# A change to a kernel

A Trainium2 kernel in raw Bass. Each change is traced through the code before it is run; then its result is given, and at the end why.

## The inputs

From the reference program:

~~~python
D_MODEL = 1024
BATCH = 1
SEQ = 2048
DEPTH = 1
DEC_BATCH = 8
DEC_SEQ = 8
PAST_LEN = 4096
PAGE_SIZE = 128
HD = 64
N_ATT_HEADS = D_MODEL // 128
ATT_WIDTH = N_ATT_HEADS * HD
MLSTM_HEADS = 4
MLSTM_WIDTH = D_MODEL - ATT_WIDTH
MLSTM_HD = MLSTM_WIDTH // MLSTM_HEADS
ROT_DIM = HD // 4
ROPE_THETA = 500000.0
DILATED = ((128, 1), (512, 4), (2048, 16))
MAX_WINDOW = 2048
BLOCK = 128
CONV_W = 4
CHUNK = 128
D_FF = 4 * D_MODEL
EPS = 1e-6
IN_SIZES = (ATT_WIDTH, ATT_WIDTH, ATT_WIDTH, 2 * MLSTM_WIDTH, MLSTM_WIDTH, MLSTM_WIDTH, 2 * MLSTM_HEADS)
IN_COLS = sum(IN_SIZES)
IN_SPLITS = tuple(int(s) for s in np.cumsum(IN_SIZES)[:-1])
kernel_name = 'dilated_swa_mlstm_hybrid_step'
_drawn_inputs = setup_inputs
def setup_inputs(seed: int = 0) -> dict:
    key = jax.random.key(seed)
    ks = jax.random.split(key, 20)
    nrm = jax.random.normal
    wb = min(MAX_WINDOW, PAST_LEN)
    f_bias = jnp.linspace(3.0, 6.0, MLSTM_HEADS, dtype=jnp.float32)[None, :] + 0.1 * nrm(ks[9], (DEPTH, MLSTM_HEADS))
    i_bias = 0.1 * nrm(ks[10], (DEPTH, MLSTM_HEADS))
    return {
        'x_prompt': nrm(ks[0], (BATCH, SEQ, D_MODEL), jnp.float32),
        'x_sample': nrm(ks[1], (DEC_BATCH, DEC_SEQ, D_MODEL), jnp.float32),
        'cache_win_k': nrm(ks[2], (DEPTH, DEC_BATCH, wb, N_ATT_HEADS, HD), jnp.float32),
        'cache_win_v': nrm(ks[3], (DEPTH, DEC_BATCH, wb, N_ATT_HEADS, HD), jnp.float32),
        'state_conv': nrm(ks[4], (DEPTH, DEC_BATCH, CONV_W - 1, 2 * MLSTM_WIDTH), jnp.float32),
        'state_C': 0.2 * nrm(ks[5], (DEPTH, DEC_BATCH, MLSTM_HEADS, MLSTM_HD, MLSTM_HD), jnp.float32),
        'state_n': 0.2 * nrm(ks[6], (DEPTH, DEC_BATCH, MLSTM_HEADS, MLSTM_HD), jnp.float32),
        'state_m': jax.random.uniform(ks[7], (DEPTH, DEC_BATCH, MLSTM_HEADS), jnp.float32, 0.0, 4.0),
        'norm1_g': 1.0 + 0.01 * nrm(ks[8], (DEPTH, D_MODEL)),
        'w_in': nrm(ks[11], (DEPTH, D_MODEL, IN_COLS)) * D_MODEL ** -0.5,
        'b_gate': jnp.concatenate([i_bias, f_bias], axis=-1),
        'w_conv': nrm(ks[12], (DEPTH, CONV_W, 2 * MLSTM_WIDTH)) * CONV_W ** -0.5,
        'b_conv': 0.01 * nrm(ks[13], (DEPTH, 2 * MLSTM_WIDTH)),
        'mh_norm_g': 1.0 + 0.01 * nrm(ks[14], (DEPTH, MLSTM_WIDTH)),
        'w_out': nrm(ks[15], (DEPTH, D_MODEL, D_MODEL)) * D_MODEL ** -0.5,
        'norm2_g': 1.0 + 0.01 * nrm(ks[16], (DEPTH, D_MODEL)),
        'w_up': nrm(ks[17], (DEPTH, D_MODEL, D_FF)) * D_MODEL ** -0.5,
        'w_down': nrm(ks[18], (DEPTH, D_FF, D_MODEL)) * D_FF ** -0.5,
        'norm_f_g': 1.0 + 0.01 * nrm(ks[19], (D_MODEL,)),
    }
def setup_inputs(seed=0):
    import zlib
    import numpy as np
    out = dict(_drawn_inputs(seed))
    spreads = {}
    factors = {'norm1_g': 2.942,
     'mh_norm_g': 45.689,
     'norm2_g': 32.355,
     'norm_f_g': 32.677,
     'b_conv': 8.0}
    for name, (base, spread) in spreads.items():
        noise = np.random.default_rng([zlib.crc32(name.encode()), seed]).standard_normal(out[name].shape)
        drawn = base * np.exp(spread * noise) if base else spread * noise
        out[name] = __import__('jax').numpy.asarray(drawn.astype(out[name].dtype))
    for name, factor in factors.items():
        out[name] = (out[name] * factor).astype(out[name].dtype)
    return out
~~~

## The kernel

This version passes the check below. Parts that the changes do not touch are left out, as marked.

~~~python
import numpy as np
import concourse.bass as bass
from concourse import mybir
from contextlib import ExitStack
F32 = mybir.dt.float32
F32R = mybir.dt.float32r
BF16 = mybir.dt.bfloat16
ALU = mybir.AluOpType
ACT = mybir.ActivationFunctionType
AX = mybir.AxisListType
P = 128
D = 1024
KC = D // P
SEQ = 2048
DEC_B, DEC_T = 8, 8
# ... lines 16 to 19 left out
H, HD = 8, 64
# ... lines 21 to 38 left out
class Chain:
    def __init__(self, eng, sem):
        self.eng, self.sem, self.n, self.moved = eng, sem, 0, 0
    def mark(self, ins):
        ins.then_inc(self.sem, 1)
        self.n += 1
    def wait(self):
        self.eng.wait_ge(self.sem, self.n + self.moved)
    def link(self, ins):
        self.mark(ins)
        self.wait()
    def loop(self, trips, per):
        return _ChainLoop(self, trips, per)
class _ChainLoop:
    def __init__(self, chain, trips, per):
        self.chain, self.trips, self.per = chain, trips, per
# ... lines 55 to 58 left out
        self.chain.moved = i * self.per
# ... lines 60 to 63 left out
        self.chain.n = self.start + self.trips * self.per
        self.chain.moved = 0
        return self.fori.__exit__(*e)
class Norm:
    def __init__(self, nc, sem, tag, rows_of, xb, xn, small, gain, hi, lo, tr, ident):
        self.nc, self.rows_of, self.xb, self.xn, self.small, self.gain = nc, rows_of, xb, xn, small, gain
        self.hi, self.lo, self.tr, self.ident = hi, lo, tr, ident
        self.x_in = [sem(f"{tag}_x_in{s}") for s in range(2)]
        self.ssq, self.var, self.root, self.xn_ready, self.turned, self.hi_ready, self.lo_ready = (
            sem(f"{tag}_{n}") for n in ("ssq", "var", "root", "xn", "turned", "hi", "lo"))
    def load(self, sp, T, s, first):
        if not first:
            sp.wait_ge(self.xn_ready, T - 1)
        sp.dma_start(self.xb[:, s], self.rows_of(T)).then_inc(self.x_in[s], 16)
# ... lines 78 to 128 left out
    def sync_group(self, sp, n, between=None):
# ... lines 130 to 164 left out
    def pe_group(self, pe, n, after=None):
# ... lines 166 to 169 left out
def split_products(nc, out, pairs, last_inc=None, before=None, part=None):
    n = len(pairs)
    for k in part or range(n):
        ah, al, bh, bl = pairs[k]
        if before:
            before(k)
        nc.tensor.matmul(out, ah, bh, start=(k == 0), stop=False)
        nc.tensor.matmul(out, ah, bl, start=False, stop=False)
        ins = nc.tensor.matmul(out, al, bh, start=False, stop=(k == n - 1))
    if last_inc is not None and k == n - 1:
        ins.then_inc(last_inc, 1)
    return ins
# ... lines 182 to 188 left out
        ins = nc.tensor.matmul(out, a, bl, start=False, stop=(k == n - 1))
# ... lines 190 to 192 left out
def project(K):
    nc, sem = K.nc, K.sem
    GT0, GN = (0, 8), (8, 9)
    SPLIT = 8 * P
    W = KC * 512
    RAW_AT = 3 * W + 2 * D
    ACC_AT = RAW_AT + 2 * (4 + SPLIT)
    with ExitStack() as ctx:
        def sb(name, shape, dt=F32):
            return ctx.enter_context(nc.sbuf_tensor("p1_" + name, shape, dt))
# ... lines 203 to 207 left out
        w_hi = [sb("w_hi0", [P, KC, 512], F32R), front("w_hi1", W, [P, KC, 512], F32R)]
        w_lo = [sb("w_lo0", [P, KC, 512], F32R), front("w_lo1", 2 * W, [P, KC, 512], F32R)]
# ... lines 210 to 235 left out
        bank = [ctx.enter_context(nc.psum_tensor(f"p1_bank{i}", [P, 512], F32)) for i in range(8)]
        ident = K.ident
        wq_in, wt_in, hi_half, lo_half = sem("p1_wq_in"), sem("p1_wt_in"), sem("p1_hi_half"), sem("p1_lo_half")
        gain_in = sem("p1_gain_in")
        const_in, hi_ready, lo_ready = sem("p1_const_in"), sem("p1_w_hi"), sem("p1_w_lo")
# ... lines 241 to 249 left out
        xv = K.x.rearrange("(t p) d -> t p d", p=P)
# ... lines 251 to 330 left out
        def _(pool):
# ... lines 332 to 335 left out
            def lo(E, dst, hi, src):
                pool.wait_ge(hi_ready, E + 1)
                nc.gpsimd.tensor_tensor(dst, src, hi.bitcast(F32), ALU.subtract).then_inc(lo_ready, 1)
# ... lines 339 to 511 left out
        def _(dve):
# ... lines 513 to 515 left out
            def lo_first(g):
                dve.wait_ge(lo_ready, 13 * g + 8)
                for e, (rounded, split) in enumerate(((hi_half, lo_half), (hi_ready, lo_ready))):
                    dve.wait_ge(rounded, (5 * g + 1, 13 * g + 9)[e])
                    k = slice(4 * e, 4 * e + 4)
                    v.tensor_tensor(w_lo[0][:, k], w_raw[:, k], w_hi[0][:, k].bitcast(F32), ALU.subtract).then_inc(split, 1)
# ... lines 522 to 550 left out
            def tile_out(g, b, j, t, kind):
# ... lines 552 to 560 left out
                st = stage[:, slot].rearrange("p (h d) -> p h d", h=H)
# ... lines 562 to 625 left out
        def _(pe):
            pe.wait_ge(K.ident_ready, K.ident_value)
            def gates(g, q, part=None):
                at, w = GC[g][q], GW[g][q]
                stacked_products(nc, bank[GB[q]][0:LO_AT + 8, 0:w],
                                 [(wg[:, k], hT_hi[:, k, at:at + w], hT_lo[:, k, at:at + w]) for k in range(KC)],
                                 gate_mm, part=part)
# ... lines 633 to 662 left out
            def tokens(g, b, j, turn=False):
                n = GN[g]
                for t in range(n):
# ... lines 666 to 672 left out
                    def split(k):
                        if t == 0 and k in (0, 4):
                            pe.wait_ge((lo_half, lo_ready)[k // 4], b + (5 * g + 1, 13 * g + 9)[k // 4])
# ... lines 676 to 731 left out
        self.K, self.bank = K, bank
# ... lines 733 to 756 left out
        K, s, t = self.K, self.s, self.t
# ... lines 758 to 763 left out
        K, nc, s, t = self.K, self.K.nc, self.s, self.t
# ... lines 765 to 772 left out
        K, nc, s = self.K, self.K.nc, self.s
# ... lines 774 to 781 left out
        K, nc, s, t = self.K, self.K.nc, self.s, self.t
# ... lines 783 to 792 left out
        K, nc, s, t = self.K, self.K.nc, self.s, self.t
# ... lines 794 to 811 left out
        own = self.own = Chain(act, s["act_step"])
# ... lines 813 to 816 left out
        A, s, t, own = self.K.nc.scalar.activation, self.s, self.t, self.own
# ... lines 818 to 822 left out
        own.mark(A(self.WTI, self.MP, ACT.Exp, bias=self.NGT))
# ... lines 824 to 826 left out
        chain = self.chain = Chain(dve, s["own"])
# ... lines 828 to 834 left out
        s, chain = self.s, self.chain
# ... lines 836 to 840 left out
        s, t, chain = self.s, self.t, self.chain
# ... lines 842 to 851 left out
        K, s, RP = self.K, self.s, self.RP
# ... lines 853 to 920 left out
def mix_prompt(K):
    nc, sem = K.nc, K.sem
    HW = HD + 2
# ... lines 924 to 926 left out
    with ExitStack() as ctx:
        def sb(name, shape, dt=F32):
            return ctx.enter_context(nc.sbuf_tensor("mx_" + name, shape, dt))
# ... lines 930 to 942 left out
        part = [front(f"part{a}", 2, H, HW) for a in range(3)]
# ... lines 944 to 1126 left out
        def _(act):
# ... lines 1128 to 1142 left out
            def weights(m):
                act.wait_ge(s["arg"], m + 1)
                if m:
                    after(act, T.taken["S", m - 1, 0])
                for h in range(MH):
                    ins = A(wm[:, h], arg[:, h], ACT.Exp, bias=K.tab_p[:, 0, MH * m + h:MH * m + h + 1])
                ins.then_inc(s["wm"], 1)
# ... lines 1150 to 1224 left out
                    taken_out(v.tensor_tensor(scT[:], rot[T.bank(("S", m, 0))][:].rearrange("p (h t) -> p h t", h=MH), wm[:], ALU.mult))
# ... lines 1226 to 1273 left out
                    taken_out(v.tensor_copy(probsT[:, g % 2, 512:1024], rot[T.bank(("pt", g, 1))][:]))
# ... lines 1275 to 1281 left out
        def _(pe):
# ... lines 1283 to 1310 left out
            def turn(g):
                for i in range(2):
                    pe.wait_ge(s["exps"], 2 * g + i + 1)
                    group = ("pt", g, i)
                    out = open_group(group)
                    for k in range(4):
                        ins = tp(out[:, P * k:P * (k + 1)], probs[:, g % 2, 512 * i + P * k:512 * i + P * (k + 1)], K.ident[:])
                    made(ins)
# ... lines 1319 to 1371 left out
class OutHead:
    def __init__(self, K):
        place, sem = K.place, K.sem
        self.K = K
        self.w_hi = place("out_w_hi", 0, [P, KC, D], F32R)
        at = REC_AT
        self.w_raw = place("out_w_raw", at, [P, KC, D])
        self.w_lo = place("out_w_lo", at, [P, KC, D], F32R)
        self.pt = [place("out_pt0", at + 8192, [P, 3, H, HD + 2]), place("out_pt1", SHARED_AT, [P, 3, H, HD + 2])]
        ma0, mb0 = place("out_ma0", at + 9776, [P, AW]), place("out_mb0", at + 10288, [P, AW])
        self.st = place("out_st", at + 10800, [P, 2, 8, 3, H])
# ... lines 1383 to 1385 left out
        self.ma, self.mb = (ma0, ma1), (mb0, mb1)
        self.xt = [place(f"out_xt{q}", at + 512 + D * q, [P, D]) for q in range(3)]
        self.prod = place("out_prod", at + 3584, [P, 3, H, HD])
        self.mT_hi = place("out_mT_hi", at + 5120, [P, 2, KC, P], F32R)
        self.mT_lo = place("out_mT_lo", at + 7168, [P, 2, KC, P], F32R)
        self.xn = place("out_xn", at + 9216, [P, D])
        self.small = place("out_small", at + 10240, [P, 8])
        self.prod_first = place("out_prod_first", TOP, [P, 3, H, HD])
        self.xg = place("out_xg", TOP + 17408, [P, D])
        self.w_in = [sem(f"out_w_in{q}") for q in range(4)]
        self.w_hi_ready = [sem(f"out_w_hi{q}") for q in range(4)]
# ... lines 1397 to 1408 stand in the diff
    def rest(self, eng, engine, q):
        eng.wait_ge(self.w_hi_ready[q], 1)
        engine.tensor_tensor(self.w_lo[:, 2 * q:2 * q + 2], self.w_raw[:, 2 * q:2 * q + 2],
                             self.w_hi[:, 2 * q:2 * q + 2].bitcast(F32), ALU.subtract).then_inc(self.w_lo_ready[q], 1)
    def exp(self, act, t):
        act.wait_ge(self.shifted, t + 1)
        S = self.st[:, t % 2]
        self.K.nc.scalar.activation(S[:, 1], S[:, 1], ACT.Exp).then_inc(self.exps, 1)
    def shift(self, dve, chain, t):
        v, p = self.K.nc.vector, t % 2
        neg, S = self.pt[p][:, :, :, HD + 1], self.st[:, p]
        dve.wait_ge(self.tile_in[p], 32 * (t // 2) + 32)
# ... lines 1421 to 1436 stand in the diff
        chain.link(ins)
        chain.link(v.tensor_tensor(prod[:, 0], prod[:, 0], prod[:, 1], ALU.add))
        v.tensor_tensor(self.ma[p][:].rearrange("p (h d) -> p h d", h=H), prod[:, 0], prod[:, 2],
                        ALU.add).then_inc(self.mixed, 1)
        dve.wait_ge(self.mixed, t + 1)
class MlpHead:
    def __init__(self, K):
        place, sem = K.place, K.sem
# ... lines 1445 to 1483 left out
class Turns:
# ... lines 1485 to 1500 left out
    def turned(self, kind, b, i):
# ... lines 1502 to 1517 left out
def mix_sample(K):
    nc, sem = K.nc, K.sem
# ... lines 1520 to 1524 left out
    with ExitStack() as ctx:
        def sb(name, shape, dt=F32):
            return ctx.enter_context(nc.sbuf_tensor("sm_" + name, shape, dt))
        O = K.out
# ... lines 1529 to 1550 left out
        st = sb("st", [P, 2, 8])
# ... lines 1552 to 1561 left out
        hh = knew[:].rearrange("p (h d) -> p h d", h=MH)
        sq = qs[:].rearrange("p (h d) -> p h d", h=MH)
        maskS = rec("maskS", NS, NS)
        seq1 = rec("seq1", NS, DEC_B)
        sm = rec("sm", NS, 10, MH)
        bank = [ctx.enter_context(nc.psum_tensor(f"sm_bank{i}", [P, 512], F32)) for i in range(8)]
        SC, PV, ML = (3, 4), 5, (6, 7)
        s = {n: sem("sm_" + n) for n in (
            "arg_in", "ml_in", "C_in", "C_out", "tab_in", "clear", "pe_ml", "act_ml", "own", "pool_own", "dC", "C_new",
            "hb_ready", "fin", "rows_out", "turned", "copied_a", "copied_d", "scores", "masked", "maxed", "exps", "inverse",
            "summed", "o_ready", "vnew_in", "kwm", "n_turned", "n_rows")}
# ... lines 1573 to 1575 left out
        block = ctx.enter_context(nc.Block(no_gpsimd_drain=True))
# ... lines 1577 to 1579 left out
        DC = [[part[i:i + 3] for i in range(0, 16, 3)] for part in DC]
# ... lines 1581 to 1583 left out
        def _(sp):
# ... lines 1585 to 1606 left out
            for b in range(DEC_B - 1):
                if b + 2 < DEC_B:
                    sp.wait_ge(s["turned"], T.turned("k", b, 11))
                    load_k(b + 2)
                if b == 5:
# ... lines 1612 to 1614 left out
                    for q in range(2):
                        O.load_w(sp, q)
# ... lines 1617 to 1632 stand in the diff
                sp.dma_start(K.mix[S0:S0 + NS, HD * h:HD * (h + 1)].rearrange("(b t) d -> t b d", t=DEC_T),
                             osb[r:r + DEC_T, :, HD * e:HD * (e + 1)]).then_inc(K.mix_out, 16)
            sp.wait_ge(s["rows_out"], 32)
        @block.gpsimd
        def _(pool):
            g = nc.gpsimd
            own = Chain(pool, s["pool_own"])
# ... lines 1640 to 1657 left out
            pool.wait_ge(s["turned"], T.turned("k", 6, 11))
            for q in range(3):
                pool.wait_ge(O.w_in[q], 16)
                g.tensor_copy(O.w_hi[:, 2 * q:2 * q + 2], O.w_raw[:, 2 * q:2 * q + 2]).then_inc(O.w_hi_ready[q], 1)
# ... lines 1662 to 1665 left out
        def _(act):
# ... lines 1667 to 1669 left out
            def keys(b):
                for x in range(0, 12, 2):
                    n = 3 * b + x // 4
                    act.wait_ge(s["turned"], T.turned("k", b, x))
                    if x % 4 == 0 and n >= 2:
                        act.wait_ge(s["scores"], 4 * ((n - 2) // 3) + (n - 2) % 3 + 1)
                    A(kT[:, n % 2, :, P * (x % 4):P * (x % 4 + 1)], bank[T.bank("k", b, x)][:].rearrange("p (h c) -> p h c", h=PAIRS),
                      ACT.Copy).then_inc(s["copied_a"], 1)
            def exps(b):
                p = b % 2
                act.wait_ge(s["maxed"], b + 1)
                A(pr[:, p], pr[:, p], ACT.Exp, bias=st[:, p, 4:5], accum_out=st[:, p, 5:6]).then_inc(s["exps"], 1)
            def probs(b):
                for i in (0, 2):
                    act.wait_ge(s["turned"], T.turned("p", b, i))
                    if i == 0 and b:
                        act.wait_ge(s["summed"], b)
                    A(pT[:, 4 * i:4 * i + 4], bank[T.bank("p", b, i)][:].rearrange("p (x r) -> p x r", x=4),
                      ACT.Copy).then_inc(s["copied_a"], 1)
            act.wait_ge(s["turned"], T.turned("q", 0, 0))
# ... lines 1690 to 1704 left out
            for e in range(2):
                ins = A(num[:, 2 * e:2 * e + 2], bank[ML[e]][0:NS, 0:2 * VW].rearrange("p (h c) -> p h c", h=2), ACT.Copy)
# ... lines 1707 to 1710 left out
            for b in range(2, DEC_B):
                keys(b)
                probs(b - 1)
                exps(b)
                if b == 2:
# ... lines 1716 to 1724 stand in the diff
            chain = Chain(dve, s["own"])
            def bc(ap, w):
                return ap.rearrange("p (h a) -> p h a", a=1).broadcast_to([NS, MH, w])
            def keys(b, ci):
                for x in (4 * ci + 1, 4 * ci + 3):
                    n = 3 * b + ci
                    dve.wait_ge(s["turned"], T.turned("k", b, x))
# ... lines 1732 to 1735 left out
            def masked(b, c):
# ... lines 1737 to 1739 left out
                if c == 0 and b >= 2:
                    dve.wait_ge(s["turned"], T.turned("p", b - 2, 3))
                table = mask[:, 512 * c:512 * (c + 1)] if c < 3 else mask_new[:, b]
                v.tensor_tensor_reduce(pr[:, p, 512 * c:512 * c + w], bank[SC[n % 2]][:, 0:w], table, 1.0, 2 * NEG,
                                       ALU.add, ALU.max, st[:, p, c:c + 1]).then_inc(s["masked"], 1)
            def maxed(b):
                p = b % 2
                dve.wait_ge(s["masked"], 4 * b + 4)
                v.reduce_max(st[:, p, 4:5], st[:, p, 0:4], AX.X, negate=True).then_inc(s["maxed"], 1)
# ... lines 1749 to 1756 left out
            def probs(b):
                for i in (1, 3):
                    dve.wait_ge(s["turned"], T.turned("p", b, i))
                    if i == 1 and b:
                        dve.wait_ge(s["summed"], b)
# ... lines 1762 to 1766 left out
            def second_half(b, between=None):
                p = b % 2
                probs(b)
                if between:
                    between()
                dve.wait_ge(s["exps"], b + 1)
                v.reciprocal(st[:, p, 6:7], st[:, p, 5:6]).then_inc(s["inverse"], 1)
                dve.wait_ge(s["summed"], b + 1)
                dve.wait_ge(s["inverse"], b + 1)
                v.tensor_scalar(osb[:, b], bank[PV][:, 0:2 * HD], st[:, p, 6:7], None, ALU.mult).then_inc(s["o_ready"], 1)
# ... lines 1777 to 1792 left out
            dve.wait_ge(s["turned"], T.turned("new", 0, 0))
# ... lines 1794 to 1834 left out
            v.tensor_tensor(obs[:], hh.rearrange("p h d -> p (h d)"), obs[:], ALU.mult).then_inc(s["hb_ready"], 1)
            dve.wait_ge(s["n_turned"], 1)
# ... lines 1837 to 1850 stand in the diff
            ident = K.ident
# ... lines 1852 to 1855 left out
            def keys(b, ci):
                p = b % 2
                for x in range(4 * ci, 4 * ci + 4):
# ... lines 1859 to 1861 left out
                    ins.then_inc(s["turned"], 1)
# ... lines 1863 to 1883 left out
            def second_half(b):
                p = b % 2
                pe.wait_ge(s["exps"], b + 1)
                for i in range(4):
                    dst = open_group("p", b, i)
                    if i < 3:
                        for k in range(4):
                            x = 4 * i + k
                            ins = tp(dst[:, P * k:P * (k + 1)], pr[:, p, P * x:P * (x + 1)], ident[:])
                    else:
                        ins = mm(dst[0:NS, 0:P], pr[:, p, OLD:KEYS], ident[:], start=True, stop=True)
                    ins.then_inc(s["turned"], 1)
                pe.wait_ge(v_in[p], 32 * (b // 2 + 1))
                if b == 0:
                    pe.wait_ge(s["vnew_in"], 16)
                else:
                    pe.wait_ge(s["o_ready"], b)
                after(pe, T.out("p", b, 2))
                after(pe, T.out("p", b, 3))
                for x in range(KT):
                    w = rows(x)
                    for c in range(PAIRS):
                        ins = mm(bank[PV][QW * c:QW * (c + 1), 0:2 * HD], pT[0:w, x, QW * c:QW * (c + 1)],
                                 vin[p][:, x, P * c:P * (c + 1)] if x < 12 else vnew[:, P * c:P * (c + 1)],
                                 start=(x == 0), stop=(x == KT - 1))
                ins.then_inc(s["summed"], 1)
# ... lines 1910 to 1918 left out
            for kind, src in (("q", qs), ("new", knew)):
                for c in range(PAIRS):
                    ins = tp(bank[T.bank(kind, 0, 0)][:, NS * c:NS * (c + 1)], src[:, c * P:(c + 1) * P], ident[0:NS, 0:NS])
                ins.then_inc(s["turned"], 1)
            tp(bank[ML[0]][:, 0:BH], n32[:], ident[0:BH, 0:BH]).then_inc(s["pe_ml"], 1)
# ... lines 1924 to 1951 left out
            second_half(1)
# ... lines 1953 to 1955 left out
            tp(bank[ML[0]][0:BH, 0:MD], Cs[:, :, MD:VW].rearrange("p e a -> p (e a)"), ident[:])
            tp(bank[ML[0]][0:MH, MD:2 * MD], K.C[:, :, MD:VW].rearrange("p h a -> p (h a)"), ident[:]).then_inc(s["n_turned"], 1)
            second_half(2)
            for b in range(4, DEC_B):
# ... lines 1960 to 1965 stand in the diff
    HEAD = 6
    with ExitStack() as ctx:
# ... lines 1968 to 1989 stand in the diff
                if t + 2 < NP:
                    O.load(sp, t + 2)
                if t + 2 == NP:
                    sp.wait_ge(K.mix_out, 16 * H)
                    sp.dma_start(O.ma[0][0:NS], K.mix[SEQ:NT, 0:AW]).then_inc(rows_in, 16)
                    sp.dma_start(O.mb[0][0:NS], K.mix[SEQ:NT, AW:D]).then_inc(rows_in, 16)
                if 1 <= t and t + 2 <= NP:
                    if t - 1 < HEAD:
# ... lines 1998 to 2004 stand in the diff
        @block.gpsimd
        def _(pool):
            g = nc.gpsimd
            pool.wait_ge(gain_in, 16)
            for n in range(HEAD):
                pool.wait_ge(added, 2 * n + 2)
                if n:
                    pool.wait_ge(scaled, n)
                g.tensor_tensor(xg[:], xt[n % 3][:], M.gain2[:], ALU.mult).then_inc(gained, 1)
            pool.wait_ge(M.wu_hi_ready, 1)
            g.tensor_tensor(M.wu_lo0[:], M.wu_raw[:], M.wu_hi0[:].bitcast(F32), ALU.subtract).then_inc(M.wu_lo_ready, 1)
        @block.scalar
        def _(act):
            A = nc.scalar.activation
            nc.scalar.preload_act_table_set(LN_EXP)
            def hi(t):
                p, w = t % 2, width(t)
                act.wait_ge(turned, t + 1)
                if t >= 2:
                    act.wait_ge(prod_mm, 2 * t - 2)
                for e in range(2):
                    ins = A(O.mT_hi[:, p, 4 * e:4 * e + 4, 0:w],
                            bank[2 * p + e][:].rearrange("p (k c) -> p k c", k=4)[:, :, 0:w], ACT.Copy)
                ins.then_inc(hi_ready, 1)
            def store(t):
                act.wait_ge(added, 2 * t + 2)
                act.dma_start(K.x2[t * P:(t + 1) * P, :], xt[t % 3][:]).then_inc(x2_out[t % 3], 16)
            def norm_hi(n):
                p = (n + 1) % 2
                act.wait_ge(n_turned, n + 1)
                for e in range(2):
# ... lines 2036 to 2043 stand in the diff
                    act.wait_ge(added, 2 * n + 2)
                    if n:
                        act.wait_ge(n_turned, n)
                    A(xn[:], xt[n % 3][:], ACT.Square, accum_out=small[:, 0:1]).then_inc(ssq, 1)
# ... lines 2048 to 2051 left out
                if 0 <= t - 1 < HEAD:
                    n = t - 1
                    act.wait_ge(var, n + 1)
                    A(small[:, 2:3], small[:, 1:2], ACT.Ln).then_inc(root, 1)
                    act.wait_ge(root, 2 * n + 1)
# ... lines 2057 to 2063 stand in the diff
                    act.wait_ge(newton, n + 1)
                    act.wait_ge(gained, n + 1)
                    A(xn[:], xg[:], ACT.Copy, scale=small[:, 7:8]).then_inc(scaled, 1)
                if t == HEAD + 5:
                    act.wait_ge(M.wu_in, 16)
                    A(M.wu_hi0[:], M.wu_raw[:], ACT.Copy).then_inc(M.wu_hi_ready, 1)
        @block.vector
        def _(dve):
# ... lines 2072 to 2074 left out
            def lo(t):
                p, w = t % 2, width(t)
                dve.wait_ge(hi_ready, t + 1)
                for e in range(2):
                    dst = O.mT_lo[:, p, 4 * e:4 * e + 4, 0:P] if t < NP else O.mT_hi[:, p, 4 * e:4 * e + 4, NS:2 * NS]
                    ins = v.tensor_tensor(dst,
                                          bank[2 * p + e][:].rearrange("p (k c) -> p k c", k=4)[:, :, 0:w],
                                          O.mT_hi[:, p, 4 * e:4 * e + 4, 0:w].bitcast(F32), ALU.subtract)
                ins.then_inc(lo_ready, 1)
            def add(t):
                rows, x = width(t), xt[t % 3]
                dve.wait_ge(x_in[t % 3], 16 * (t // 3) + 16)
                for e in range(2):
                    dve.wait_ge(prod_mm, 2 * t + e + 1)
                    v.tensor_tensor(x[0:rows, 512 * e:512 * e + 512], x[0:rows, 512 * e:512 * e + 512],
                                    bank[4 + 2 * (t % 2) + e][0:rows, :], ALU.add).then_inc(added, 1)
            def add_last():
                x, part = xt[NP % 3], slice(0, NS)
                dve.wait_ge(x_in[NP % 3], 16 * (NP // 3) + 16)
                for e in range(2):
                    dve.wait_ge(prod_mm, 2 * NP + e + 1)
                    cols, ps = slice(512 * e, 512 * e + 512), bank[4 + 2 * (NP % 2) + e]
                    chain.link(v.tensor_tensor(x[part, cols], x[part, cols], ps[0:NS, :], ALU.add))
                    v.tensor_tensor(x[part, cols], x[part, cols], ps[NS:2 * NS, :], ALU.add).then_inc(added, 1)
            def norm_lo(n):
                p = (n + 1) % 2
                dve.wait_ge(n_hi, n + 1)
                for e in range(2):
                    ins = v.tensor_tensor(M.hT_lo[:, 4 * e:4 * e + 4, P * n:P * (n + 1)],
                                          bank[2 * p + e][:].rearrange("p (k c) -> p k c", k=4),
                                          M.hT_hi[:, 4 * e:4 * e + 4, P * n:P * (n + 1)].bitcast(F32), ALU.subtract)
                ins.then_inc(n_lo, 1)
            def inverse_root(n):
                q = small
                dve.wait_ge(root, 2 * n + 2)
                chain.link(v.tensor_scalar(q[:, 5:6], q[:, 3:4], q[:, 3:4], q[:, 1:2], ALU.mult, ALU.mult))
                chain.link(v.tensor_scalar(q[:, 6:7], q[:, 5:6], -0.5, 1.5, ALU.mult, ALU.add))
# ... lines 2112 to 2121 stand in the diff
                elif t - 1 == NP:
                    add_last()
                if t + 2 < NP:
                    O.shift(dve, chain, t + 2)
# ... lines 2126 to 2130 left out
                if 0 <= t - 1 < HEAD:
# ... lines 2132 to 2138 stand in the diff
            def turn(t):
                p, w = t % 2, width(t)
                if t < NP:
                    pe.wait_ge(O.mixed, t + 1)
                else:
                    pe.wait_ge(rows_in, 32)
                if t >= 2:
                    pe.wait_ge(lo_ready, t - 1)
                if 0 <= t - 3 < HEAD:
                    pe.wait_ge(n_lo, t - 2)
                for k in range(KC):
                    m = (O.ma if k < 4 else O.mb)[p]
                    ins = nc.tensor.transpose(bank[2 * p + k // 4][:, (k % 4) * P:(k % 4) * P + w],
                                              m[0:w, (k % 4) * P:(k % 4 + 1) * P], K.ident[0:w, 0:w])
                ins.then_inc(turned, 1)
            def norm_turn(n):
                p = (n + 1) % 2
                pe.wait_ge(scaled, n + 1)
                pe.wait_ge(lo_ready, n + 2)
                for k in range(KC):
                    ins = nc.tensor.transpose(bank[2 * p + k // 4][:, (k % 4) * P:(k % 4 + 1) * P],
                                              xn[:, k * P:(k + 1) * P], K.ident[:])
# ... lines 2161 to 2169 stand in the diff
                    pe.wait_ge(added, 2 * t + e - 3)
                if t == NP:
                    stacked_products(nc, bank[4 + 2 * p + e][:],
                                     [(O.mT_hi[:, p, k], O.w_hi[:, k, 512 * e:512 * e + 512],
                                       O.w_lo[:, k, 512 * e:512 * e + 512]) for k in range(KC)], prod_mm)
# ... lines 2175 to 2183 stand in the diff
                products(t, 1)
                if 0 <= t - 1 < HEAD:
                    norm_turn(t - 1)
def mlp(K):
    nc, sem = K.nc, K.sem
# ... lines 2189 to 2191 left out
    G = len(GN)
    with ExitStack() as ctx:
        def sb(name, shape, dt=F32):
            return ctx.enter_context(nc.sbuf_tensor("mlp_" + name, shape, dt))
# ... lines 2196 to 2207 left out
        u_hi = [sb(f"u_hi{s}", [P, 2, 6 * P], F32R) for s in range(2)]
        u_lo = [sb(f"u_lo{s}", [P, 2, 6 * P], F32R) for s in range(2)]
        acc = sb("acc", [P, 6, D])
        fin = sb("fin", [P, 8, 6])
        assert nc.sbuf_base <= K.front_at + 4 * TOP
        bank = [ctx.enter_context(nc.psum_tensor(f"mlp_bank{i}", [P, 512], F32)) for i in range(8)]
        acc_in, y_out, copied = sem("mlp_acc_in"), sem("mlp_y_out"), sem("mlp_copied")
        wu_in, wu_hi_ready, wu_lo_ready = M.wu_in, M.wu_hi_ready, M.wu_lo_ready
        wd_in, wd_hi_ready, wd_lo_ready = sem("mlp_wd_in"), sem("mlp_wd_hi"), sem("mlp_wd_lo")
        up_mm, u2_ready, u_hi_ready, u_lo_ready = sem("mlp_up_mm"), sem("mlp_u2"), sem("mlp_u_hi"), sem("mlp_u_lo")
        relu_done, gain_f_in = sem("mlp_relu"), sem("mlp_gain_f_in")
        down_mm, summed, own = sem("mlp_down_mm"), sem("mlp_summed"), sem("mlp_own")
# ... lines 2220 to 2222 left out
        xv = K.x2.rearrange("(t p) d -> t p d", p=P)
        N0 = GN[0]
        x_in = [sem(f"mlp_n_x_in{p}") for p in range(2)]
        ssq, var, root, newton, gained, scaled, n_turned, n_hi, n_lo = (
            sem("mlp_n_" + n) for n in ("ssq", "var", "root", "newton", "gained", "scaled", "turned", "hi", "lo"))
        TURNS = {(14, 3): 0, (14, 5): 1, (15, 0): 2, (15, 1): 3, (15, 2): 4, (15, 3): 5}
        block = ctx.enter_context(nc.Block(no_gpsimd_drain=True))
        @block.sync
        def _(sp):
# ... lines 2232 to 2236 left out
            def load_x(T):
                if T >= 2:
                    sp.wait_ge(scaled, T - 1)
                sp.dma_start(xb[:, T % 2], xv[N0 + T]).then_inc(x_in[T % 2], 16)
# ... lines 2241 to 2287 left out
        def _(pool):
# ... lines 2289 to 2295 left out
            def split_u(g, E, s):
                w = PIECE[g]
                for k in range(4):
# ... lines 2299 to 2301 left out
                    cols = slice(w * q, end - NS if g == G - 1 and q else end)
# ... lines 2303 to 2309 left out
            for g in range(G):
                split_u(g, FB * g, 0)
                def step(f, j, up=True, down=True, u=True):
                    E = f + FB * g
# ... lines 2314 to 2335 left out
        def _(act):
# ... lines 2337 to 2348 left out
            def round_u(g, E, s, used=None):
# ... lines 2350 to 2359 left out
                for k in range(4):
# ... lines 2361 to 2364 left out
                    cols = slice(w * q, w * q + w)
# ... lines 2366 to 2423 left out
            for g in range(G):
# ... lines 2425 to 2433 left out
                def step(f, j, up=True, down=True, u=True):
                    E = f + FB * g
# ... lines 2436 to 2469 left out
        def _(dve):
# ... lines 2471 to 2495 left out
            def add_last():
                t = GN[G - 1] - 1
                dve.wait_ge(down_mm, GN[G - 1] * FB + DB[G - 1])
                for part in (slice(0, NS), slice(NS, 2 * NS)):
                    for e in range(2):
                        cols = slice(512 * e, 512 * e + 512)
# ... lines 2502 to 2585 left out
        def _(pe):
# ... lines 2587 to 2605 left out
            def down(g, f, s, turn=False):
# ... lines 2607 to 2609 left out
                for t in range(n):
                    done = n * f + (DB[g] + t)
                    if not (isinstance(f, int) and f == 0 and t < 2):
                        pe.wait_ge(summed, done - 1 if t else done)
# ... lines 2614 to 2644 left out
def mixers(K):
    with ExitStack() as ctx:
        def sb(name, shape):
            return ctx.enter_context(K.nc.sbuf_tensor("shared_" + name, shape, F32))
        K.k_first = K.place("k_first", 0, [P, 12, AW])
        K.C = sb("C", [P, MH, MD + 1])
        K.qs, K.knew = sb("qs", [NS, AW]), sb("knew", [NS, AW])
        K.mq, K.mkk = sb("mq", [P, MH, NS]), sb("mkk", [P, MH, NS])
        K.n32 = sb("n32", [DEC_B * MH, MD])
        K.state_out, K.mix_out = K.sem("state_out"), K.sem("mix_out")
        K.to_mlp = MlpHead(K)
        K.mlp_sems = K.sem_count()
        K.out = OutHead(K)
        kept = K.sem_count()
        mix_prompt(K)
        K.end_stage(kept)
        mix_sample(K)
        K.end_stage(kept)
INPUTS = [
    ("x", (ROWS, D)), ("norm1_g", (D,)), ("rot", (P, 2, TILES, 2 * ROT)), ("w_gate", (P, KC, 8)), ("b_gate", (8,)),
    ("w_conv", (P, 8, CONVW)), ("b_conv", (P, 8)), ("k_scale", (P, 8)), ("state_conv", (24, 2 * MW)),
# ... lines 2666 to 2681 left out
def hybrid_step(nc, ins, outs, debug=None):
    K = Kernel()
    K.nc, K.o = nc, outs
    K.x, K.norm1_g, K.rot, K.w_gate, K.b_gate = (ins[n] for n in ("x", "norm1_g", "rot", "w_gate", "b_gate"))
    K.w_conv, K.b_conv, K.k_scale, K.state_conv = (ins[n] for n in ("w_conv", "b_conv", "k_scale", "state_conv"))
    K.w_qk, K.w_tok, K.ins = ins["w_qk"], ins["w_tok"], ins
    K.new_conv_prompt = outs["conv_prompt"].rearrange("a b w c -> (a b w) c")
    K.new_conv_sample = outs["conv_sample"].rearrange("a b w c -> (a b w) c")
# ... lines 2690 to 2692 left out
    K.proj = dram("proj", (5, ROWS, AW))
    K.win = {KK: outs["win_k_prompt"].rearrange("a z s h d -> (a z s) (h d)"),
             VK: outs["win_v_prompt"].rearrange("a z s h d -> (a z s) (h d)")}
    K.qkt = dram("qkt", (8, P, NT))
    K.dram = dram
    K.parts = dram("parts", (3, SEQ, H * (HD + 2)))
    K.mix = dram("mix", (ROWS, D))
    K.x2 = dram("x2", (ROWS, D))
    K.gate_rows = dram("gate_rows", (2, NCH * MH, P))
    K.gate_sample = dram("gate_sample", (2, DEC_B * MH, DEC_T))
    K.ng_rows = dram("ng_rows", (NCH * MH, P))
    K.ng_sample = dram("ng_sample", (DEC_B * MH, DEC_T))
    with ExitStack() as ctx:
        stage_sems = []
        def sem(name):
            stage_sems.append(nc.alloc_semaphore(name=name))
            return stage_sems[-1]
        K.sem = sem
        K.ident = ctx.enter_context(nc.sbuf_tensor("ident", [P, P], F32))
        K.tab_p = ctx.enter_context(nc.sbuf_tensor("tab_p", [P, 4, NCH * MH], F32))
        K.tab_s = ctx.enter_context(nc.sbuf_tensor("tab_s", [NS, 4, MH], F32))
        K.wti = ctx.enter_context(nc.sbuf_tensor("wti", [P, (NCH + DEC_B) * MH], F32))
        K.ident_ready, K.ident_value = ctx.enter_context(nc.semaphore("ident_ready")), 2
        with nc.Block(no_gpsimd_drain=True) as block:
            @block.gpsimd
            def _(pool):
                nc.gpsimd.memset(K.ident[:], 0.0).then_inc(K.ident_ready, 1)
                pool.wait_ge(K.ident_ready, 1)
                nc.gpsimd.affine_select(out=K.ident[:], in_=K.ident[:], compare_op=ALU.not_equal, fill=1.0, base=0,
# ... lines 2722 to 2726 left out
        K.end_stage, K.sem_count = end_stage, lambda: len(stage_sems)
        front_at = K.front_at = -(-nc.sbuf_base // 32) * 32
        with nc.sbuf_tensor("front", [P, FRONT], F32):
# ... lines 2730 to 2737 left out
def lay_out(i):
    c = np.ascontiguousarray
    w_in = np.asarray(i["w_in"])[0]
    cols = lambda a, n: w_in[:, a:a + n].reshape(KC, P, n).transpose(1, 0, 2)
# ... lines 2742 to 2785 left out
    ins = {n: nc.dram_tensor("in_" + n, s, F32, kind="ExternalInput").ap() for n, s in INPUTS}
    outs = {n: nc.dram_tensor("out_" + n, s, F32, kind="ExternalOutput").ap() for n, s in OUTPUTS}
# ... lines 2788 to 2790 left out
~~~

## The check

Each version is built for the chip and then run in the instruction-level simulator with its race detector on. The run must end, and the outputs must be finite and agree with the reference within bounds. A version can fail by a data race, a semaphore race, a deadlock, NaN or inf, wrong values, a read of memory that it has not written, or a refusal by the build. The simulator fills memory that was never written with NaN and refuses most reads of bytes that still belong to an earlier tile.

## Change 1, to the kernel above

~~~diff
--- before.py
+++ after.py
@@ -1397,12 +1397,47 @@
         self.w_lo_ready = [sem(f"out_w_lo{q}") for q in range(4)]
         self.tile_in = [sem(f"out_tile_in{q}") for q in range(2)]
         self.shifted, self.exps, self.mixed, self.own = (sem("out_" + n) for n in ("shifted", "exps", "mixed", "own"))
+        self.x_in = [sem(f"out_x_in{q}") for q in range(3)]
+        self.turned, self.hi_ready, self.lo_ready, self.prod_mm = (
+            sem("out_" + n) for n in ("turned", "hi", "lo", "prod_mm"))
     def load_w(self, sp, q):
         sp.dma_start(self.w_raw[:, 2 * q:2 * q + 2], self.K.ins["w_out"][:, 2 * q:2 * q + 2, :]).then_inc(self.w_in[q], 16)
     def load(self, sp, t):
         K, p, rows = self.K, t % 2, slice(t * P, (t + 1) * P)
         sp.dma_start(self.pt[p][:], K.parts[:, rows, :].rearrange("a p (h c) -> p a h c", h=H)).then_inc(self.tile_in[p], 16)
         sp.dma_start(self.mb[p][:], K.mix[rows, AW:D]).then_inc(self.tile_in[p], 16)
+    def load_x(self, sp, t):
+        sp.dma_start(self.xt[t % 3][:], self.K.x[t * P:(t + 1) * P, :]).then_inc(self.x_in[t % 3], 16)
+    def turn_first(self, pe, t, bank):
+        pe.wait_ge(self.mixed, t + 1)
+        for k in range(KC):
+            m = (self.ma if k < 4 else self.mb)[t]
+            ins = self.K.nc.tensor.transpose(bank[2 * t + k // 4][:, (k % 4) * P:(k % 4 + 1) * P],
+                                             m[:, (k % 4) * P:(k % 4 + 1) * P], self.K.ident[:])
+        ins.then_inc(self.turned, 1)
+    def hi_first(self, act, t, bank):
+        act.wait_ge(self.turned, t + 1)
+        for e in range(2):
+            ins = self.K.nc.scalar.activation(self.mT_hi[:, t, 4 * e:4 * e + 4],
+                                              bank[2 * t + e][:].rearrange("p (k c) -> p k c", k=4), ACT.Copy)
+        ins.then_inc(self.hi_ready, 1)
+    def lo_first(self, dve, t, bank):
+        dve.wait_ge(self.hi_ready, t + 1)
+        for e in range(2):
+            ins = self.K.nc.vector.tensor_tensor(self.mT_lo[:, t, 4 * e:4 * e + 4],
+                                                 bank[2 * t + e][:].rearrange("p (k c) -> p k c", k=4),
+                                                 self.mT_hi[:, t, 4 * e:4 * e + 4].bitcast(F32), ALU.subtract)
+        ins.then_inc(self.lo_ready, 1)
+    def products_first(self, pe, e, bank, part):
+        cols = slice(512 * e, 512 * e + 512)
+        def split(k):
+            if e == 0 and k % 2 == 0:
+                pe.wait_ge(self.w_lo_ready[k // 2], 1)
+        if e == 0:
+            pe.wait_ge(self.lo_ready, 1)
+        split_products(self.K.nc, bank[4 + e][:],
+                       [(self.mT_hi[:, 0, k], self.mT_lo[:, 0, k], self.w_hi[:, k, cols], self.w_lo[:, k, cols])
+                        for k in range(KC)], self.prod_mm, split, part=part)
     def round(self, act, q):
         act.wait_ge(self.w_in[q], 16)
         self.K.nc.scalar.activation(self.w_hi[:, 2 * q:2 * q + 2], self.w_raw[:, 2 * q:2 * q + 2], ACT.Copy).then_inc(self.w_hi_ready[q], 1)
@@ -1421,16 +1456,22 @@
         chain.link(v.tensor_tensor(S[:, 0, 0], neg[:, 0], neg[:, 1], ALU.min))
         chain.link(v.tensor_tensor(S[:, 0, 1], S[:, 0, 0], neg[:, 2], ALU.min))
         v.tensor_tensor(S[:, 1], S[:, 0, 1:2].broadcast_to([P, 3, H]), neg, ALU.subtract).then_inc(self.shifted, 1)
-    def combine(self, dve, chain, t):
+    def weights(self, dve, chain, t):
         v, p = self.K.nc.vector, t % 2
         q, S = self.pt[p], self.st[:, p]
-        prod = self.prod if t else self.prod_first
         dve.wait_ge(self.exps, t + 1)
         chain.link(v.tensor_tensor(S[:, 3], S[:, 1], q[:, :, :, HD], ALU.mult))
         chain.link(v.tensor_tensor(S[:, 4, 0], S[:, 3, 0], S[:, 3, 1], ALU.add))
         chain.link(v.tensor_tensor(S[:, 4, 1], S[:, 4, 0], S[:, 3, 2], ALU.add))
         chain.link(v.reciprocal(S[:, 4, 2], S[:, 4, 1]))
         chain.link(v.tensor_tensor(S[:, 2], S[:, 1], S[:, 4, 2:3].broadcast_to([P, 3, H]), ALU.mult))
+    def combine(self, dve, chain, t):
+        self.weights(dve, chain, t)
+        self.blend(dve, chain, t)
+    def blend(self, dve, chain, t):
+        v, p = self.K.nc.vector, t % 2
+        q, S = self.pt[p], self.st[:, p]
+        prod = self.prod if t else self.prod_first
         for a in range(3):
             ins = v.tensor_tensor(prod[:, a], q[:, a, :, 0:HD],
                                   S[:, 2, a].rearrange("p (h d) -> p h d", d=1).broadcast_to([P, H, HD]), ALU.mult)
@@ -1617,16 +1658,20 @@
                 if b:
                     sp.wait_ge(s["summed"], b)
                     load_v(b + 1)
+                if b == 5:
+                    for q in range(2, 4):
+                        O.load_w(sp, q)
+                    for t in range(2):
+                        O.load(sp, t)
                 if b == 3:
                     sp.wait_ge(s["hb_ready"], 1)
                     sp.dma_start(K.mix[S0:S0 + NS, AW:D], obs[:]).then_inc(s["fin"], 16)
                     sp.wait_ge(s["n_rows"], 1)
                     sp.dma_start(K.o["n_sample"][0].rearrange("b h d -> (b h) d"), n32[:]).then_inc(s["fin"], 16)
                     sp.dma_start(K.o["n_prompt"][0, 0], qs[0:MH, 0:MD]).then_inc(s["fin"], 16)
-            for q in range(2, 4):
-                O.load_w(sp, q)
-            for t in range(2):
-                O.load(sp, t)
+            sp.wait_ge(s["summed"], DEC_B - 1)
+            for t in range(3):
+                O.load_x(sp, t)
             sp.wait_ge(s["o_ready"], DEC_B)
             for h in range(H):
                 r, e = QW * (h // 2) + DEC_T * (h % 2), h % 2
@@ -1716,9 +1761,12 @@
                     act.wait_ge(s["own"], MEAN_SQUARE)
                     own.link(A(sm[:, 3], sm[:, 2], ACT.Ln))
                     own.link(A(sm[:, 4], sm[:, 3], ACT.Exp, scale=-0.5))
+            O.exp(act, 0)
             probs(DEC_B - 1)
-            O.exp(act, 0)
             O.round(act, 3)
+            O.hi_first(act, 0, bank)
+            O.exp(act, 1)
+            O.hi_first(act, 1, bank)
         @block.vector
         def _(dve):
             v = nc.vector
@@ -1837,14 +1885,19 @@
             chain.link(v.tensor_copy(n32[:], bank[ML[0]][0:BH, 0:MD]))
             v.tensor_copy(qs[0:MH, 0:MD], bank[ML[0]][0:MH, MD:2 * MD]).then_inc(s["n_rows"], 1)
             second_half(2)
+            O.chain = Chain(dve, O.own)
+            def first_weights():
+                O.shift(dve, O.chain, 0)
+                O.weights(dve, O.chain, 0)
             for b in range(4, DEC_B):
                 first_half(b)
-                second_half(b - 1)
-            O.chain = Chain(dve, O.own)
-            def first_tile():
-                O.shift(dve, O.chain, 0)
-                O.combine(dve, O.chain, 0)
-            second_half(DEC_B - 1, first_tile)
+                second_half(b - 1, first_weights if b == DEC_B - 1 else None)
+            second_half(DEC_B - 1, lambda: O.blend(dve, O.chain, 0))
+            O.shift(dve, O.chain, 1)
+            O.lo_first(dve, 0, bank)
+            O.rest(dve, v, 3)
+            O.combine(dve, O.chain, 1)
+            O.lo_first(dve, 1, bank)
         @block.tensor
         def _(pe):
             mm, tp = nc.tensor.matmul, nc.tensor.transpose
@@ -1960,6 +2013,12 @@
                 first_half(b)
                 second_half(b - 1)
             second_half(DEC_B - 1)
+            O.turn_first(pe, 0, bank)
+            O.products_first(pe, 0, bank, range(KC))
+            pe.wait_ge(s["o_ready"], DEC_B)
+            O.products_first(pe, 1, bank, range(4))
+            O.turn_first(pe, 1, bank)
+            O.products_first(pe, 1, bank, range(4, KC))
 def project_out(K):
     nc, sem = K.nc, K.sem
     NP = SEQ // P
@@ -1968,22 +2027,17 @@
         O, M = K.out, K.to_mlp
         xt, xn, small, xg = O.xt, O.xn, O.small, O.xg
         bank = [ctx.enter_context(nc.psum_tensor(f"out_bank{i}", [P, 512], F32)) for i in range(8)]
-        x_in = [sem(f"out_x_in{q}") for q in range(3)]
+        x_in = O.x_in
         rows_in = sem("out_rows_in")
         x2_out = M.x2_out
-        turned, hi_ready, lo_ready, prod_mm, added = (sem("out_" + n) for n in ("turned", "hi", "lo", "prod_mm", "added"))
+        turned, hi_ready, lo_ready, prod_mm, added = O.turned, O.hi_ready, O.lo_ready, O.prod_mm, sem("out_added")
         gain_in, ssq, var, root, newton, gained, scaled, n_turned, n_hi, n_lo = (
             sem("out_n_" + n) for n in ("gain_in", "ssq", "var", "root", "newton", "gained", "scaled", "turned", "hi", "lo"))
         block = ctx.enter_context(nc.Block(no_gpsimd_drain=True))
-        xv = K.x.rearrange("(t p) d -> t p d", p=P)
         def width(t):
             return P if t < NP else NS
         @block.sync
         def _(sp):
-            def load_x(t):
-                sp.dma_start(xt[t % 3][:], xv[t]).then_inc(x_in[t % 3], 16)
-            for t in range(3):
-                load_x(t)
             sp.dma_start(M.gain2[:], K.ins["norm2_g"].partition_broadcast(P)).then_inc(gain_in, 16)
             for t in range(NP + 1):
                 sp.wait_ge(turned, t + 1)
@@ -1998,7 +2052,7 @@
                         sp.wait_ge(ssq, t)
                         sp.wait_ge(gained, t)
                     sp.wait_ge(x2_out[(t - 1) % 3], 16 * ((t - 1) // 3 + 1))
-                    load_x(t + 2)
+                    O.load_x(sp, t + 2)
                 if t == HEAD + 3:
                     sp.wait_ge(scaled, HEAD)
                     sp.dma_start(M.wu_raw[:], K.ins["w_up"][0]).then_inc(M.wu_in, 16)
@@ -2036,8 +2090,6 @@
                     ins = A(M.hT_hi[:, 4 * e:4 * e + 4, P * n:P * (n + 1)],
                             bank[2 * p + e][:].rearrange("p (k c) -> p k c", k=4), ACT.Copy)
                 ins.then_inc(n_hi, 1)
-            hi(0)
-            O.exp(act, 1)
             for t in range(NP + 2):
                 if 0 <= t - 1 < HEAD:
                     n = t - 1
@@ -2057,7 +2109,7 @@
                     A(small[:, 3:4], small[:, 2:3], ACT.Exp, scale=-0.5).then_inc(root, 1)
                 if t + 2 < NP:
                     O.exp(act, t + 2)
-                if t + 1 <= NP:
+                if 2 <= t + 1 <= NP:
                     hi(t + 1)
                 if 0 <= t - 1 < HEAD:
                     n = t - 1
@@ -2112,10 +2164,6 @@
                 if n:
                     dve.wait_ge(scaled, n)
                 v.tensor_scalar(q[:, 7:8], q[:, 6:7], q[:, 3:4], None, ALU.mult).then_inc(newton, 1)
-            O.rest(dve, v, 3)
-            lo(0)
-            O.shift(dve, chain, 1)
-            O.combine(dve, chain, 1)
             for t in range(NP + 2):
                 if 0 <= t - 1 < NP:
                     add(t - 1)
@@ -2132,7 +2180,7 @@
                     inverse_root(t - 1)
                 if t + 2 < NP:
                     O.combine(dve, chain, t + 2)
-                if t + 1 <= NP:
+                if 2 <= t + 1 <= NP:
                     lo(t + 1)
         @block.tensor
         def _(pe):
@@ -2161,9 +2209,6 @@
                 ins.then_inc(n_turned, 1)
             def products(t, e):
                 p, w = t % 2, width(t)
-                def split(k):
-                    if t == 0 and k % 2 == 0:
-                        pe.wait_ge(O.w_lo_ready[k // 2], 1)
                 if e == 0:
                     pe.wait_ge(lo_ready, t + 1)
                 if t >= 2:
@@ -2175,9 +2220,8 @@
                     return
                 split_products(nc, bank[4 + 2 * p + e][0:w, :],
                                [(O.mT_hi[:, p, k, 0:w], O.mT_lo[:, p, k, 0:w], O.w_hi[:, k, 512 * e:512 * e + 512],
-                                 O.w_lo[:, k, 512 * e:512 * e + 512]) for k in range(KC)], prod_mm, split)
-            turn(0)
-            for t in range(NP + 1):
+                                 O.w_lo[:, k, 512 * e:512 * e + 512]) for k in range(KC)], prod_mm)
+            for t in range(1, NP + 1):
                 products(t, 0)
                 if t + 1 <= NP:
                     turn(t + 1)
~~~

### Trace

1. Hunks in order.
- `OutHead`: semaphores `x_in`, `turned`, `hi_ready`, `lo_ready`, `prod_mm` move in. New `load_x` (`xt`), `turn_first` (banks `2t`, `2t+1`), `hi_first`, `lo_first` (`mT_hi`, `mT_lo`), `products_first` (bank `4+e`).
- `combine` splits into `weights` and `blend`.
- Sync in `mix_sample`: `load_w(2..3)` and `load(0..1)` move to `b == 5`; three `load_x` follow `summed >= 7`.
- ScalarE: `O.exp(0)` moves ahead of `probs(7)`; `hi_first(0)`, `exp(1)`, `hi_first(1)` are appended.
- VectorE: shift and weights of tile 0 enter `second_half(6)`, blend enters `second_half(7)`; `shift(1)`, `lo_first(0)`, `rest(3)`, `combine(1)`, `lo_first(1)` follow.
- TensorE: turns of tiles 0 and 1 and the products of tile 0 are appended.
- `project_out`: shared semaphores; tile 0/1 prologues removed; the TensorE loop starts at `t = 1`; the `split` waits go.

2. Counts carried over. `K.out = OutHead(K)` precedes `kept = K.sem_count()`, so the moved semaphores survive `end_stage(kept)`, as `shifted` and `mixed` must. After `mix_sample`: `turned` 2, `hi_ready` 2, `lo_ready` 2, `prod_mm` 2, `mixed` 2, `exps` 2. `split_products` with `range(4)` ends at `k = 3`, not `n - 1 = 7`, so only the second part increments. In `project_out`, `products(1, 0)` waits `lo_ready >= 2`, `turn(2)` makes `turned` 3, `hi(2)` waits 3, `add(0)` waits `prod_mm >= 1, 2`. All match. `add(0)` reads banks 4 and 5 under the new names `out_bank4/5`; with eight banks allocated in both stages they hold the same bytes, written by `products_first`.

3. Does the reordering deadlock? Sync at `b = 5` waits `summed >= 5`, then loads `pt`, `mb`. VectorE `shift(0)` in `second_half(6)` waits `tile_in[0] >= 32`, met. `weights(0)` waits `O.exps >= 1`. ScalarE reaches `O.exp(0)` after `keys(7)`, `probs(6)`, `exps(7)`. `exps(7)` needs `maxed >= 8`, from `first_half(7)`, which VectorE runs before `second_half(6)`. TensorE's `first_half(7)` also precedes its `second_half(6)`. Later, `turn_first(0)` waits `mixed >= 1` from `blend(0)`, which follows `probs(7)` only. `products_first(0)` needs `w_lo_ready[3]` from `O.rest(dve, v, 3)`, which needs `O.round(act, 3)`, issued before `hi_first(0)`. `o_ready >= 8` comes from `second_half(7)`. No cycle forms in the printed lines.

4. Banks 0 and 1, `turn_first(0)`. `SC = (3, 4)`, `PV = 5`, `ML = (6, 7)` leave banks 0 to 2 for the rotation of `Turns`; its code is left out. The last rotating groups are `("p", 7, 0..3)`. TensorE's `second_half(7)` holds `after(pe, T.out("p", b, 2))` and `after(pe, T.out("p", b, 3))`: the last ScalarE and VectorE copies. Groups 0 and 1 are read before the sum matmuls can read `pT`, and ScalarE and VectorE queues are strict FIFO. Banks 0 to 2 are free once those waits pass.

5. Banks 0/1, readers. `hi_first` waits `turned`; `lo_first` waits `hi_ready`, incremented on the last copy. The Trainium skill, "PSUM — Partial Sum Buffer", forbids ScalarE and VectorE reads of one bank and quadrant at once; the `hi_ready` wait separates them.

6. Bank 4, `products_first(0)`. Its last reader is `masked(7, c)`. `maxed(7)` waits `masked >= 32`, `exps(7)` waits `maxed >= 8`, and TensorE `second_half(7)` waits `s["exps"] >= 8`. That chain covers bank 3 as well, used by `turn_first(1)`.

7. Bank 5 is `PV`. VectorE reads it in the `osb[:, 7]` scale, which increments `o_ready`. `pe.wait_ge(s["o_ready"], DEC_B)` stands before `products_first(pe, 1, ...)`. The group in bank 5 is interrupted only by transposes into banks 2 and 3, whose `has_written` clearing stays in their own banks; `start=(k == 0)` fires once.

8. `combine(1)` neighbours. `weights(1)` waits `O.exps >= 2`; `exp(1)` waits `shifted >= 2`; `shift(1)` waits `tile_in[1] >= 32`. `st[:, 1]` is separate from `st[:, 0]`. `blend(0)` reads `S[:, 2]`, whose writer ends in `chain.link`. `turn_first(1)` waits `mixed >= 2`.

9. Removed waits. The `split` waits on `w_lo_ready` move into `products_first` for `e == 0`, on the same engine and earlier in program order, so later products inherit them. Whether `O.rest` for `q = 0..2` runs in `mix_sample` or in `project_out` is in omitted lines (1662 to 1665 follow the GpSimd `w_hi` copies); it is not guessed. How `project_out` sets up its `chain` is in omitted lines 2072 to 2074; `O.chain` gains links in `mix_sample`, and a constant there would disagree, but the line is not printed.

10. Aliased SBUF. `place` overlays `OutHead` buffers on memory that `mix_sample` also uses. `w_raw` sits at `REC_AT`, `pt[0]` at `REC_AT + 8192`, `ma0` at `+9776`, `mb0` at `+10288`, `st` at `+10800`. `rec(...)` tiles such as `maskS`, `seq1`, `sm` belong to the recurrent part. `load_w(0..1)` already writes `REC_AT .. +4096` at `b == 5` behind lines 1612 to 1614, left out. The new loads at `b == 5` come after those waits and after `hb_ready` and `n_rows` at `b == 3`, which mark the end of the recurrent work. `sp.wait_ge(s["fin"], ...)` is not printed; `obs` is read by a DMA issued at `b == 3`, and its place is not shown.

11. `pt[1]` at `SHARED_AT`, 3·8·66 = 1584 words. The name points to the shared tiles `C`, `qs`, `knew`, `n32`. DMAs at `b == 3` read `n32` and `qs`, incrementing `fin`. In the passing code the same load came on the same queue with no printed wait after the loop, and queue order does not order these DMAs, so a `fin` wait likely stands earlier; the only candidate before the first overlay load is 1612 to 1614, which precede the new position too. The content is unseen.

12. `xt`, `prod`, `mT_hi`, `mT_lo` use a second `at`, set in lines 1383 to 1385, left out. `xt` spans `at+512 .. at+3584`, written after `summed >= 7`, when TensorE has finished batch 6. Batch 6 uses parity 0 of `vin`; batch 7 still reads `vin[1]`. `prod` spans `at+3584 .. +5120`, `mT_hi` `+5120 .. +7168`, `mT_lo` `+7168 .. +9216`. `blend(1)` and `lo_first` follow VectorE's wait `summed >= 8`; `hi_first` follows `turned`, whose transposes come after the last sum matmuls, and matmuls complete in program order. So those writes come after all TensorE work of the attention. Could `osb` lie there? Its DMAs run after `o_ready >= 8`, unordered with these writes, but its allocation is in omitted lines. Tile 1 uses `prod` only after `second_half(7)`.

13. Legality. The new operands repeat the shapes of `turn`, `hi`, `lo`, `products`: one PSUM input per VectorE op, 512 fp32 columns per matmul, no GpSimd access to PSUM.

14. Weighing. No printed line gives a fault. The riskiest printed access is the write to bank 5, closed by `pe.wait_ge(s["o_ready"], DEC_B)`. The remaining risk is an overlay race from `load_x`, `O.load` or `mT_*` against tiles whose places are left out. The forecast is a pass.

Verdict before the run: it passes the check (chance of passing: 62 in 100).

### Result

The version read memory that it had not written, or went out of bounds.

~~~text
RuntimeError: Attempt to read data for psum tensor out_bank4 (id: 27) accessed memory that's potentially conflicting with
  - sm_bank4 (line 1608, 
~~~

## Trying a fix

The message, cut after "line 1608,", refuses a read through `out_bank4` of bytes belonging to `sm_bank4`; counting the lines the change adds, 1608 is the `sm_bank` allocation. The call `O.products_first(pe, 0, bank, range(KC))` in `mix_sample` fills bank 4 through that handle, and the call for `e = 1` fills bank 5. `project_out` then allocates `out_bank0` to `out_bank7`, its loop now starts at `products(1, 0)`, which writes banks 6 and 7, and `add(0)` reads banks 4 and 5 through handles that never wrote them. Moving tile 0's products across the boundary set it off; step 2 counted equal bytes as enough. One set of tensors must stay allocated from the write to the read. Handing over the whole list cures bank 5 too; recomputing the products would undo the change.

~~~diff
--- before.py
+++ after.py
@@ -1606,5 +1606,6 @@
         seq1 = rec("seq1", NS, DEC_B)
         sm = rec("sm", NS, 10, MH)
-        bank = [ctx.enter_context(nc.psum_tensor(f"sm_bank{i}", [P, 512], F32)) for i in range(8)]
+        O.banks = ExitStack()
+        bank = O.bank = [O.banks.enter_context(nc.psum_tensor(f"sm_bank{i}", [P, 512], F32)) for i in range(8)]
         SC, PV, ML = (3, 4), 5, (6, 7)
         s = {n: sem("sm_" + n) for n in (
@@ -2027,5 +2028,6 @@
         O, M = K.out, K.to_mlp
         xt, xn, small, xg = O.xt, O.xn, O.small, O.xg
-        bank = [ctx.enter_context(nc.psum_tensor(f"out_bank{i}", [P, 512], F32)) for i in range(8)]
+        ctx.enter_context(O.banks)
+        bank = O.bank
         x_in = O.x_in
         rows_in = sem("out_rows_in")
~~~

`add(0)` now reads banks 4 and 5 through the tensors that TensorE wrote. The eight banks stay allocated between the stages and are released when `project_out` closes, so the total remains eight and no count moves. The risk is the left-out calling code: a PSUM allocation between the two stages would find no space. An SBUF overlay race hidden by the first refusal is also possible. The refusal came in `project_out`, so `mix_sample` ran through; a pass is likely. Chance of passing: 82 in 100.

The patched version passed the check.

The run confirms that keeping the `sm_bank` tensors allocated into `project_out` removes the refusal and that no second fault stops the check; the patched version was not run on a chip. The patch adds no instruction and no wait, and it takes back none of the moved work. Where both lists lie on the same banks, as the message shows for bank 4, a chip does the same with it as without it, so it only quiets the check; the handover merely no longer rests on two allocations coinciding. The try slips in "`products(1, 0)`, which writes banks 6 and 7": that call writes bank 6, and `products(1, 1)` writes bank 7.

## Why change 1 failed

The deciding rule is the check's: most reads of bytes that still belong to an earlier tile are refused, and this read is among them. Before the change, `products(0, 0)` wrote `out_bank4` ahead of `add(0)`, so writer and reader shared an allocation.

Likely only the checker objects: `add(0)` waits `prod_mm >= 1`, and the Trainium skill, "PSUM — Partial Sum Buffer", says that nothing resets PSUM data within a process. On the chip: not run.

The trace in hindsight. Step 2 reached the place and wrongly took equal bytes as enough for the check: "they hold the same bytes, written by `products_first`." The question left unasked was who writes those bytes under the name `out_bank4` before the first read. The two lists are separate `psum_tensor` allocations in separate `ExitStack` contexts, and `range(1, NP + 1)` drops the only earlier write under the later name.

Step 14 therefore said falsely "No printed line gives a fault" and ranked the write to bank 5 as the riskiest access. The counts of step 2 recount correctly. The overlay risks of steps 10 to 12 were only left open; the patch does not touch those lines, and the patched version passes in the simulator.

To carry over. When a write moves into an earlier stage and its reader stays in the later one, check that both use the same tensor allocation, live across the boundary. A fresh tensor on the same bytes, here a `psum_tensor`, should be written under its own name before its first read, or the simulator refuses most reads of it.
